# Six row buffers instead of five, strip scratch moved into the last buffer, and an explicit scale-to-store handshake

A Trainium2 kernel in Tile, reviewed for correctness before it was run.

## The reference

~~~python
import numpy as np
def setup_inputs():
    B, H, S = (2, 8, 2112)
    max_rel = 16
    return {'logits': np.random.randn(B, H, S, S).astype(np.float32), 'rel_bias': np.random.randn(H, 2 * max_rel + 1).astype(np.float32)}
def reference(logits, rel_bias):
    B, H, S, _ = logits.shape
    max_rel = 16
    pos = np.arange(S)
    rel = pos[:, None] - pos[None, :]
    rel_clipped = np.clip(rel, -max_rel, max_rel) + max_rel
    bias = rel_bias[:, rel_clipped].copy()
    logits = logits + bias[None, :, :, :]
    logits = logits - logits.max(axis=-1, keepdims=True)
    exp = np.exp(logits)
    return (exp / exp.sum(axis=-1, keepdims=True)).astype(np.float32)
import numpy as _np_drawn
_drawn = setup_inputs
def setup_inputs():
    _np_drawn.random.seed(92544728)
    return _drawn()
~~~

## The kernel before

This version passed the check below.

~~~python
from contextlib import ExitStack
import concourse.bass as bass
import concourse.tile as tile
from concourse import bass_utils, mybir
from concourse._compat import with_exitstack
FP32 = mybir.dt.float32
INT32 = mybir.dt.int32
EXP = mybir.ActivationFunctionType.Exp
ALU = mybir.AluOpType
@with_exitstack
def kernel_body(
    ctx: ExitStack,
    tc: tile.TileContext,
    logits: bass.AP,
    rel_bias: bass.AP,
    out: bass.AP,
):
    nc = tc.nc
    P = 128
    B, H, S, S2 = logits.shape
    assert S == S2
    MR = 16
    W = 2 * MR + 1
    Q = P // (B * H)
    T = S // Q
    assert Q * B * H == P and T * Q == S and T % W == 0
    M = T // W
    R = 4
    HALF = 2
    BUFS = 5
    N = T // R
    assert N * R == T
    FW = S + T - 1
    NB = (FW - 2 * MR) // W
    assert NB * W + 2 * MR == FW
    RS = R * S
    NEAR = 7
    const = ctx.enter_context(tc.tile_pool(name="const", bufs=1))
    F = const.tile([P, FW], FP32, tag="F", name="F")
    rbP = const.tile([P, W], FP32, tag="rbP", name="rbP")
    qi = const.tile([P, NB], INT32, tag="qi", name="qi")
    mm = const.tile([P, NB], INT32, tag="mm", name="mm")
    qm = const.tile([P, NB], FP32, tag="qm", name="qm")
    eq = const.tile([P, NB], FP32, tag="eq", name="eq")
    lt = const.tile([P, NB], FP32, tag="lt", name="lt")
    gt = const.tile([P, NB], FP32, tag="gt", name="gt")
    rest = const.tile([P, NB], FP32, tag="rest", name="rest")
    L = [const.tile([P, RS], FP32, tag=f"L{u}", name=f"L{u}") for u in range(BUFS)]
    tot = [const.tile([P, R], FP32, tag=f"tot{u}", name=f"tot{u}") for u in range(BUFS)]
    def rows(t, start, run=RS):
        return bass.AP(
            tensor=t.tensor, offset=t.offset + start * S, ap=[[T * S, P], [1, run]]
        )
    section = ctx.enter_context(tc.tile_critical(name="rows"))
    loaded = [nc.alloc_semaphore(f"loaded{u}") for u in range(BUFS)]
    stored = [nc.alloc_semaphore(f"stored{u}") for u in range(BUFS)]
    table = nc.alloc_semaphore("table")
    blocks_ready = nc.alloc_semaphore("blocks_ready")
    strip = nc.alloc_semaphore("strip")
    added = nc.alloc_semaphore("added")
    summed = nc.alloc_semaphore("summed")
    inverted = nc.alloc_semaphore("inverted")
    scaled = nc.alloc_semaphore("scaled")
    def take(eng, sem, v):
        eng.wait_ge(sem, v).then_inc(sem, -v)
    def load(eng, u, start):
        eng.dma_start(out=L[u][:], in_=rows(logits, start)).then_inc(loaded[u], 16)
    def store(eng, u, start):
        eng.dma_start(out=rows(out, start), in_=L[u][:]).then_inc(stored[u], 16)
    def reload(eng, u, start):
        take(eng, stored[u], 16)
        load(eng, u, start)
    def add(eng, u, s0, start):
        x = L[u]
        x3 = bass.AP(
            tensor=x.tensor,
            offset=x.offset + (s0 + HALF - 1) * S,
            ap=[[list(x.ap[0])[0], P], [-S, HALF], [1, S]],
        )
        F3 = bass.AP(
            tensor=F.tensor,
            offset=(F.offset + T - HALF - s0) - start,
            ap=[[list(F.ap[0])[0], P], [1, HALF], [1, S]],
        )
        eng.tensor_tensor(out=x3, in0=x3, in1=F3, op=ALU.add).then_inc(added, 1)
    def exps(eng, u, first):
        for s0 in range(0, R, HALF):
            take(eng, added, 1)
            if s0 == 0:
                first()
            for i in range(s0, s0 + HALF):
                x = L[u][:, i * S : (i + 1) * S]
                e = eng.activation(out=x, in_=x, func=EXP, accum_out=tot[u][:, i : i + 1])
            e.then_inc(summed, 1)
    def vec(eng, u, start, last=False):
        take(eng, loaded[u], 16)
        for s0 in range(0, R, HALF):
            add(eng, u, s0, start)
        for s0 in range(0, R, HALF):
            take(eng, summed, 1)
            t = tot[u][:, s0 : s0 + HALF]
            eng.reciprocal(out=t, in_=t).then_inc(inverted, 1)
            take(eng, inverted, 1)
            for i in range(s0, s0 + HALF):
                x = L[u][:, i * S : (i + 1) * S]
                e = eng.tensor_scalar_mul(out=x, in0=x, scalar1=tot[u][:, i : i + 1])
        if last:
            e.then_inc(scaled, 1)
    def passes(eng, n0, n1, body):
        k = (n1 - n0) // BUFS * BUFS
        with eng.Fori(n0 * R, (n0 + k - BUFS) * R + 1, BUFS * R) as i:
            for u in range(BUFS):
                body((n0 + u) % BUFS, i + u * R)
        for n in range(n0 + k, n1):
            body(n % BUFS, n * R)
    def strip_of(eng):
        assert M * Q & (M * Q - 1) == 0
        low = rbP[:, W - 1 : W]
        high = rbP[:, 0:1]
        pitch = list(F.ap[0])[0]
        blocks = bass.AP(tensor=F.tensor, offset=F.offset + MR, ap=[[pitch, P], [W, NB], [1, W]])
        rev = bass.AP(
            tensor=rbP.tensor,
            offset=rbP.offset + W - 1,
            ap=[[list(rbP.ap[0])[0], P], [0, NB], [-1, W]],
        )
        def wide(t):
            return bass.AP(
                tensor=t.tensor, offset=t.offset, ap=[[list(t.ap[0])[0], P], [1, NB], [0, W]]
            )
        def step(ins):
            ins.then_inc(strip, 1)
            take(eng, strip, 1)
        take(eng, blocks_ready, 2)
        step(eng.tensor_single_scalar(out=qi[:], in_=qi[:], scalar=M * Q - 1, op=ALU.bitwise_and))
        step(eng.tensor_tensor(out=qm[:], in0=qi[:], in1=mm[:], op=ALU.subtract))
        for m, op in ((eq, ALU.is_equal), (lt, ALU.is_gt), (gt, ALU.is_lt)):
            step(eng.tensor_scalar(out=m[:], in0=qm[:], scalar1=0.0, scalar2=None, op0=op))
        take(eng, table, 16 * B)
        step(eng.tensor_scalar(out=rest[:], in0=lt[:], scalar1=low, scalar2=None, op0=ALU.mult))
        step(eng.tensor_copy(out=F[:, 0:MR], in_=low.to_broadcast([P, MR])))
        step(
            eng.scalar_tensor_tensor(
                out=rest[:], in0=gt[:], scalar=high, in1=rest[:], op0=ALU.mult, op1=ALU.add
            )
        )
        step(eng.tensor_copy(out=F[:, FW - MR : FW], in_=high.to_broadcast([P, MR])))
        step(eng.tensor_tensor(out=blocks, in0=wide(eq), in1=rev, op=ALU.mult))
        step(eng.tensor_tensor(out=blocks, in0=blocks, in1=wide(rest), op=ALU.add))
    with nc.Block() as block:
        @block.sync
        def _(eng):
            for r in range(R):
                eng.dma_start(
                    out=L[0][:, r * S : (r + 1) * S], in_=rows(logits, r, S)
                ).then_inc(loaded[0], 16)
            for u in range(1, BUFS):
                load(eng, u, u * R)
            passes(eng, BUFS, N, lambda u, start: reload(eng, u, start))
            for n in range(N - BUFS, N):
                take(eng, stored[n % BUFS], 16)
        @block.gpsimd
        def _(eng):
            eng.iota(qi[:], pattern=[[0, NB]], base=0, channel_multiplier=M).then_inc(
                blocks_ready, 1
            )
            eng.iota(mm[:], pattern=[[1, NB]], base=1 - M, channel_multiplier=0).then_inc(
                blocks_ready, 1
            )
        @block.scalar
        def _(eng):
            for b in range(B):
                eng.dma_start(
                    out=rbP[b * H * Q : (b + 1) * H * Q],
                    in_=bass.AP(
                        tensor=rel_bias.tensor,
                        offset=rel_bias.offset,
                        ap=[[W, H], [0, Q], [1, W]],
                    ),
                ).then_inc(table, 16)
            def out_of(*ns):
                return lambda: [store(eng, n % BUFS, n * R) for n in ns]
            exps(eng, 0, out_of())
            for n in range(1, NEAR - 1):
                exps(eng, n % BUFS, out_of(n - 1))
            exps(eng, (NEAR - 1) % BUFS, out_of())
            passes(
                eng,
                NEAR,
                N - 2,
                lambda u, start: exps(
                    eng, u, lambda: store(eng, (u - 2) % BUFS, start - 2 * R)
                ),
            )
            exps(eng, (N - 2) % BUFS, out_of(N - 4, N - 3))
            exps(eng, (N - 1) % BUFS, out_of(N - 2))
            take(eng, scaled, 1)
            store(eng, (N - 1) % BUFS, (N - 1) * R)
        @block.vector
        def _(eng):
            strip_of(eng)
            eng.wait_ge(loaded[0], 16 * R).then_inc(loaded[0], 16 - 16 * R)
            passes(eng, 0, N - 1, lambda u, start: vec(eng, u, start))
            vec(eng, (N - 1) % BUFS, (N - 1) * R, last=True)
_INS = ['logits', 'rel_bias']
_OUTS = [((2, 8, 2112, 2112), 'float32')]
def kernel(**inputs):
    import numpy as _np
    import concourse.bacc as _bacc
    import concourse.tile as _tile
    from concourse import mybir as _mybir
    from concourse.bass_utils import run_bass_kernel_spmd as _run
    nc = _bacc.Bacc("TRN2", target_bir_lowering=False, num_devices=1)
    arrays, args = {}, []
    for name in _INS:
        a = _np.ascontiguousarray(inputs[name])
        if a.dtype.kind in "iu":
            a = a.astype(_np.int64)
        arrays[f"in_{name}_dram"] = a
        args.append(nc.dram_tensor(f"in_{name}_dram", a.shape, _mybir.dt.from_np(a.dtype), kind="ExternalInput").ap())
    for i, (shape, dtype) in enumerate(_OUTS):
        dt = _mybir.dt.from_np(_np.dtype(dtype))
        args.append(nc.dram_tensor(f"out_{i}_dram", shape, dt, kind="ExternalOutput").ap())
    with _tile.TileContext(nc) as tc:
        kernel_body(tc, *args)
    r = _run(nc, [arrays], core_ids=[0])
    got = tuple(r.results[0][f"out_{i}_dram"] for i in range(len(_OUTS)))
    return got[0]
~~~

## The change

The change adds a sixth row buffer, so that loads can run further ahead of the add, exp and scale pipeline. To fit it in SBUF, the seven small scratch tiles that build the bias strip `F` become slices of `L[BUFS - 1]`, and the first load of that buffer is held until the strip is `made`. Every store now waits for its own block's `scaled` increment rather than leaning on the next block's add. With 66 blocks and six buffers, the vector loop runs with no remainder.

~~~diff
--- before.py
+++ after.py
@@ -26,28 +26,26 @@
     assert Q * B * H == P and T * Q == S and T % W == 0
     M = T // W
     R = 4
     HALF = 2
-    BUFS = 5
+    BUFS = 6
     N = T // R
     assert N * R == T
     FW = S + T - 1
     NB = (FW - 2 * MR) // W
     assert NB * W + 2 * MR == FW
     RS = R * S
-    NEAR = 7
+    NEAR = 4
     const = ctx.enter_context(tc.tile_pool(name="const", bufs=1))
     F = const.tile([P, FW], FP32, tag="F", name="F")
     rbP = const.tile([P, W], FP32, tag="rbP", name="rbP")
-    qi = const.tile([P, NB], INT32, tag="qi", name="qi")
-    mm = const.tile([P, NB], INT32, tag="mm", name="mm")
-    qm = const.tile([P, NB], FP32, tag="qm", name="qm")
-    eq = const.tile([P, NB], FP32, tag="eq", name="eq")
-    lt = const.tile([P, NB], FP32, tag="lt", name="lt")
-    gt = const.tile([P, NB], FP32, tag="gt", name="gt")
-    rest = const.tile([P, NB], FP32, tag="rest", name="rest")
     L = [const.tile([P, RS], FP32, tag=f"L{u}", name=f"L{u}") for u in range(BUFS)]
     tot = [const.tile([P, R], FP32, tag=f"tot{u}", name=f"tot{u}") for u in range(BUFS)]
+    qi, mm, qm, eq, lt, gt, rest = (
+        L[BUFS - 1][:, NB * m : NB * (m + 1)] for m in range(7)
+    )
+    qi = qi.bitcast(INT32)
+    mm = mm.bitcast(INT32)
     def rows(t, start, run=RS):
         return bass.AP(
             tensor=t.tensor, offset=t.offset + start * S, ap=[[T * S, P], [1, run]]
         )
@@ -56,8 +54,9 @@
     stored = [nc.alloc_semaphore(f"stored{u}") for u in range(BUFS)]
     table = nc.alloc_semaphore("table")
     blocks_ready = nc.alloc_semaphore("blocks_ready")
     strip = nc.alloc_semaphore("strip")
+    made = nc.alloc_semaphore("made")
     added = nc.alloc_semaphore("added")
     summed = nc.alloc_semaphore("summed")
     inverted = nc.alloc_semaphore("inverted")
     scaled = nc.alloc_semaphore("scaled")
@@ -65,8 +64,9 @@
         eng.wait_ge(sem, v).then_inc(sem, -v)
     def load(eng, u, start):
         eng.dma_start(out=L[u][:], in_=rows(logits, start)).then_inc(loaded[u], 16)
     def store(eng, u, start):
+        take(eng, scaled, 1)
         eng.dma_start(out=rows(out, start), in_=L[u][:]).then_inc(stored[u], 16)
     def reload(eng, u, start):
         take(eng, stored[u], 16)
         load(eng, u, start)
@@ -91,9 +91,9 @@
             for i in range(s0, s0 + HALF):
                 x = L[u][:, i * S : (i + 1) * S]
                 e = eng.activation(out=x, in_=x, func=EXP, accum_out=tot[u][:, i : i + 1])
             e.then_inc(summed, 1)
-    def vec(eng, u, start, last=False):
+    def vec(eng, u, start):
         take(eng, loaded[u], 16)
         for s0 in range(0, R, HALF):
             add(eng, u, s0, start)
         for s0 in range(0, R, HALF):
@@ -103,10 +103,9 @@
             take(eng, inverted, 1)
             for i in range(s0, s0 + HALF):
                 x = L[u][:, i * S : (i + 1) * S]
                 e = eng.tensor_scalar_mul(out=x, in0=x, scalar1=tot[u][:, i : i + 1])
-        if last:
-            e.then_inc(scaled, 1)
+        e.then_inc(scaled, 1)
     def passes(eng, n0, n1, body):
         k = (n1 - n0) // BUFS * BUFS
         with eng.Fori(n0 * R, (n0 + k - BUFS) * R + 1, BUFS * R) as i:
             for u in range(BUFS):
@@ -131,41 +130,44 @@
         def step(ins):
             ins.then_inc(strip, 1)
             take(eng, strip, 1)
         take(eng, blocks_ready, 2)
-        step(eng.tensor_single_scalar(out=qi[:], in_=qi[:], scalar=M * Q - 1, op=ALU.bitwise_and))
-        step(eng.tensor_tensor(out=qm[:], in0=qi[:], in1=mm[:], op=ALU.subtract))
+        step(eng.tensor_single_scalar(out=qi, in_=qi, scalar=M * Q - 1, op=ALU.bitwise_and))
+        step(eng.tensor_tensor(out=qm, in0=qi, in1=mm, op=ALU.subtract))
         for m, op in ((eq, ALU.is_equal), (lt, ALU.is_gt), (gt, ALU.is_lt)):
-            step(eng.tensor_scalar(out=m[:], in0=qm[:], scalar1=0.0, scalar2=None, op0=op))
+            step(eng.tensor_scalar(out=m, in0=qm, scalar1=0.0, scalar2=None, op0=op))
         take(eng, table, 16 * B)
-        step(eng.tensor_scalar(out=rest[:], in0=lt[:], scalar1=low, scalar2=None, op0=ALU.mult))
+        step(eng.tensor_scalar(out=rest, in0=lt, scalar1=low, scalar2=None, op0=ALU.mult))
         step(eng.tensor_copy(out=F[:, 0:MR], in_=low.to_broadcast([P, MR])))
         step(
             eng.scalar_tensor_tensor(
-                out=rest[:], in0=gt[:], scalar=high, in1=rest[:], op0=ALU.mult, op1=ALU.add
+                out=rest, in0=gt, scalar=high, in1=rest, op0=ALU.mult, op1=ALU.add
             )
         )
         step(eng.tensor_copy(out=F[:, FW - MR : FW], in_=high.to_broadcast([P, MR])))
         step(eng.tensor_tensor(out=blocks, in0=wide(eq), in1=rev, op=ALU.mult))
-        step(eng.tensor_tensor(out=blocks, in0=blocks, in1=wide(rest), op=ALU.add))
+        eng.tensor_tensor(out=blocks, in0=blocks, in1=wide(rest), op=ALU.add).then_inc(made, 1)
+        eng.wait_ge(made, 1)
     with nc.Block() as block:
         @block.sync
         def _(eng):
             for r in range(R):
                 eng.dma_start(
                     out=L[0][:, r * S : (r + 1) * S], in_=rows(logits, r, S)
                 ).then_inc(loaded[0], 16)
             for u in range(1, BUFS):
+                if u == BUFS - 1:
+                    take(eng, made, 1)
                 load(eng, u, u * R)
             passes(eng, BUFS, N, lambda u, start: reload(eng, u, start))
             for n in range(N - BUFS, N):
                 take(eng, stored[n % BUFS], 16)
         @block.gpsimd
         def _(eng):
-            eng.iota(qi[:], pattern=[[0, NB]], base=0, channel_multiplier=M).then_inc(
+            eng.iota(qi, pattern=[[0, NB]], base=0, channel_multiplier=M).then_inc(
                 blocks_ready, 1
             )
-            eng.iota(mm[:], pattern=[[1, NB]], base=1 - M, channel_multiplier=0).then_inc(
+            eng.iota(mm, pattern=[[1, NB]], base=1 - M, channel_multiplier=0).then_inc(
                 blocks_ready, 1
             )
         @block.scalar
         def _(eng):
@@ -193,16 +195,14 @@
                 ),
             )
             exps(eng, (N - 2) % BUFS, out_of(N - 4, N - 3))
             exps(eng, (N - 1) % BUFS, out_of(N - 2))
-            take(eng, scaled, 1)
             store(eng, (N - 1) % BUFS, (N - 1) * R)
         @block.vector
         def _(eng):
             strip_of(eng)
             eng.wait_ge(loaded[0], 16 * R).then_inc(loaded[0], 16 - 16 * R)
-            passes(eng, 0, N - 1, lambda u, start: vec(eng, u, start))
-            vec(eng, (N - 1) % BUFS, (N - 1) * R, last=True)
+            passes(eng, 0, N, lambda u, start: vec(eng, u, start))
 _INS = ['logits', 'rel_bias']
 _OUTS = [((2, 8, 2112, 2112), 'float32')]
 def kernel(**inputs):
     import numpy as _np
~~~

## The check

The check is the build for the chip, then a run in the instruction-level simulator with its race detector on. The run must end, and the outputs must be finite and agree with the reference within bounds. The ways it can end:

A. it passes
B. a data race: two accesses to the same memory (SBUF, PSUM or DRAM) that nothing orders, a PSUM bank conflict among them
C. a semaphore race: a wait that different increments can meet, or an increment or clear that is not ordered with a wait and can change what the wait sees
D. deadlock or hang: instructions wait on each other for ever, whether the build finds the cycle, the simulator stops, or the run times out
E. NaN or inf turns up in an output or on the way
F. wrong values: finite, but they differ from the reference by more than the check allows
G. a read of memory that was never written or still holds another tile's data, or an access out of bounds
H. the build refuses the kernel: no space, an operand or instruction that the hardware rules do not allow, or a check of the builder such as low-precision accumulation
I. the chip stops the program with an error

## The review, before the run

**Sizes.** Q=8, T=264, M=8, N=66, FW=2375, NB=71, and RS=8448 floats (33792 bytes per partition). Six buffers take 202752 bytes. `F` takes 9504, `rbP` 160 and the six `tot` tiles 192, each padded to 32 bytes. The total is 212608. The Trainium skill's page on SBUF leaves about 208 KiB (212992) after the descriptor scratch. It fits with at most 384 bytes spare, which is tight if the builder reserves constants.

**Loop trips.**
- Vector: `passes(eng, 0, N, ...)` runs 11 trips of 6, giving 66 blocks.
- Sync: blocks 6 to 65 in 10 trips.
- Scalar: blocks 0 to 3 are unrolled, 4 to 63 run in 10 trips from start 16 to 232, and 64 and 65 follow. Buffer indices `(n0 + u) % BUFS` agree in all three.

**`scaled`.** Vector makes 66 increments. Stores are 0 and 1 unrolled, 2 to 61 in the loop, then 62, 63, 64 and 65, so 66 takes. Only vector increments and only scalar waits and decrements. A lag of two lets the value reach 2, as `added` already could. The k-th take needs the k-th block finished. Safe.

**`added`, `summed`, `inverted`.** Unchanged, with one producer and one consumer each.

**`loaded`, `stored`.** A reload takes `stored[u]` before writing. The store follows `scaled`, which follows the `loaded[u]` take, so only one DMA per semaphore is in flight. The four split loads of `L[0]` are collected by `wait_ge(loaded[0], 16 * R)` as before. Load n needs store n-6, which is issued inside exps n-4 or earlier, so there is no cycle.

**Scratch in `L[5]`.** The slices cover 497 of 8448 columns. The iotas write before vector takes `blocks_ready`. All vector uses precede `made`, and sync takes `made` before `load(eng, 5, ...)`. The data is ordered. `wide` uses the slice's own offset and partition pitch, and the bitcast keeps the element size. Every slice is written before it is read.

**`made`.** This place deserves the least trust. The last strip instruction does `.then_inc(made, 1)`, once in the whole program. Two engines wait on that single count:
- vector: `eng.wait_ge(made, 1)`, with no decrement;
- sync: `take(eng, made, 1)`, which is `wait_ge(made, 1).then_inc(made, -1)`.

Nothing orders sync's decrement after vector's wait. Sync has issued its first loads long before and sits at the wait when the count becomes 1. It may lower the count to 0 at once. If vector's sequencer evaluates its wait after that, it sees 0, and no later increment exists. Vector then stops, and scalar and sync stop behind it.

If both waits are released by the same update, the run continues. The result depends on timing alone. Every other semaphore here is lowered only by the engine that waits on it; this is the first with a second waiter that another engine can starve.

The vector wait cannot simply be dropped. The first `add` reads `F` just after the last strip write, and the skill's page on VectorE says a same-engine read after write needs a semaphore. The repair is two semaphores, or an increment of 2 with separate thresholds and an ordered reset. Keeping `step` on `strip` and letting vector raise `made` afterwards would also do.

A race detector that follows semaphores should report the unordered decrement on `made` against vector's wait. If it does not, timing in the simulator probably lets both waits through, with a smaller chance of a hang.

**Numerics.** Same arithmetic as before. Exp without max subtraction is unchanged and passed with this seed.

Chances: A 18%, B 3%, C 63%, D 8%, E 0.5%, F 1%, G 1%, H 5%, I 0.5%.

Forecast: C

## The result

The version failed with a semaphore race.

~~~text
SemaphoreRace: DVE (I-249) waits for semaphore $115 made >= 1 but is not ordered after SP (I-85) (decremented it to 0), which can make it false again after DVE (I-247) (incremented it to 1) met it: on hardware the wait may pass before that, after it, or never.
~~~

## The repair

A later version passed the same check. Against the failing version:

~~~diff
--- before.py
+++ after.py
@@ -145,8 +145,8 @@
         )
         step(eng.tensor_copy(out=F[:, FW - MR : FW], in_=high.to_broadcast([P, MR])))
         step(eng.tensor_tensor(out=blocks, in0=wide(eq), in1=rev, op=ALU.mult))
-        eng.tensor_tensor(out=blocks, in0=blocks, in1=wide(rest), op=ALU.add).then_inc(made, 1)
-        eng.wait_ge(made, 1)
+        step(eng.tensor_tensor(out=blocks, in0=blocks, in1=wide(rest), op=ALU.add))
+        eng.sem_inc(made, 1)
     with nc.Block() as block:
         @block.sync
         def _(eng):
~~~

## Why

**The fault.** The change adds the semaphore `made` and raises it once in the whole program. The raise is on the last instruction of `strip_of`: `eng.tensor_tensor(out=blocks, in0=blocks, in1=wide(rest), op=ALU.add).then_inc(made, 1)`.

Two engines wait for that single count.
- Vector runs `eng.wait_ge(made, 1)` directly after the instruction and leaves the value alone. This wait makes the first `add` read `F` only after the strip is written.
- Sync runs `take(eng, made, 1)` before it loads the last buffer. `take` is `eng.wait_ge(sem, v).then_inc(sem, -v)`, so it also lowers the count. This wait keeps the load from overwriting the scratch in `L[BUFS - 1]`.

**The order of events.** Sync depends on vector's increment, and so does vector's wait. No line orders sync's decrement after vector's wait, because sync's decrement waits for nothing that vector does after its wait.

Suppose the strip instruction completes and `made` becomes 1. If sync's wait passes first, its decrement puts `made` back to 0. If vector's wait is evaluated after that, it finds 0, and no later increment exists.

The tool names these three events. The DVE increment (I-247) is the strip instruction, the SP decrement (I-85) is sync's `take`, and the DVE wait (I-249) is the one "not ordered after" the decrement. The code has only one of each for `made`, so the match is unambiguous.

**The repair.** The last strip instruction goes back inside `step(...)`. That attaches an increment of `strip` to it and makes vector take `strip`. Vector alone raises, waits on and lowers `strip`, so no other engine can remove the count.

Only then does vector run `eng.sem_inc(made, 1)`. Now `made` has one raiser, vector, and one waiter, sync, which also lowers it. Vector's wait on `made` is gone, so sync's decrement has nothing left to spoil.

This is a cure, not a silencing. Both orderings the old lines provided are still there:
- Vector's first `add` still follows completion of the strip, through the take of `strip`.
- Sync's load still follows completion of the strip, because `sem_inc` stands after that take in vector's program. The increment that the take waits for is attached to the writing instruction itself.

That position matters. The Trainium skill's page on PSUM says an increment made by the sequencer alone does not show that earlier engine instructions have completed. Here the take in front of it does.

Both lines of the repair are needed. Deleting only `eng.wait_ge(made, 1)` would end the conflict over `made` but leave no wait for the strip's completion between the last write of `F` and its first read on the same engine; the waits on `loaded` that stand there concern the loads (not run).

**What had no part in it.** The repair leaves the sixth buffer, the scratch slices, the `scaled` handshake, `NEAR = 4` and the loop without remainder untouched, and the repaired version passed.

**What is not settled.** The message gives possible outcomes, not one that was observed. The evidence does not show whether the run would have hung or finished without the race detector, nor how often either would occur on hardware.

## On a chip

It could do harm: the tool says that on hardware the wait "may pass before that, after it, or never", and in the last case vector stops for good and, by the code, scalar and sync stop behind it. When the wait does pass, it passes only after the strip's increment, so by the code the fault threatens a hang rather than wrong values. This rests on the tool message and the code; no chip run is shown.

## The review in hindsight

The review named the letter and the cause. The deciding step was to list every waiter on `made` beside its only increment, and then to ask what orders the one decrement: "Nothing orders sync's decrement after vector's wait." It also compared `made` with the other semaphores and found it the only one that an engine waits on while another lowers it.

It rightly did not treat vector's wait as redundant, since the first `add` reads `F`. Its last suggested repair, "Keeping `step` on `strip` and letting vector raise `made` afterwards would also do", is the one that later passed. Its findings of safety for the SBUF budget, the `scaled` counts and the scratch are borne out as far as the check goes, because the repaired version passed with the buffers, the counts and the slices unchanged.

## What to carry to other kernels

When a change lets a second engine wait on a semaphore, list every wait and every decrement of it beside the increments. If one waiter's decrement can make another wait on the same increment false again, something must order that decrement after the other wait. Otherwise give each waiter a semaphore of its own. To signal another engine by a separate increment, first wait for completion through an increment attached to the producing instruction, or put an explicit drain in front.
